# Value projections for two heads at a time: wider weight tiles, their loading, the token-major matmuls and the unit schedule

A Trainium2 kernel in Tile, reviewed for correctness before it was run.

## The reference

~~~python
import math
import jax, jax.numpy as jnp
from jax import lax
import numpy as np
D_MODEL = 1024
BATCH = 1
SEQ = 512
DEPTH = 2
N_A = DEPTH // 2
N_B = DEPTH - N_A
MIX_W = D_MODEL
MEM_W = D_MODEL
IN_W = MIX_W + MEM_W
POOL_WINDOWS = (2, 4, 8, 16)
N_POOL = len(POOL_WINDOWS)
POOL_C = MIX_W // N_POOL
DIFF_HEADS = 4
DIFF_HD = 128
DIFF_VD = 2 * DIFF_HD
Q_BLOCK = 128
SUBLN_EPS = 1e-5
ROPE_THETA = 500000.0
ROT_DIM = DIFF_HD // 4
N_MEM = 256
MEM_HEADS = 4
MEM_HD = MEM_W // MEM_HEADS
D_FF = ((8 * D_MODEL // 3 + 255) // 256) * 256
NORM_EPS = 1e-6
kernel_name = "yoco_pool_diffattn_memory_block"
def rmsnorm(x, g, eps=NORM_EPS):
    xf = x.astype(jnp.float32)
    y = xf * lax.rsqrt(jnp.mean(xf * xf, axis=-1, keepdims=True) + eps)
    return (y * g.astype(jnp.float32)).astype(x.dtype)
def rope_tables(seq_len):
    pos = jnp.arange(seq_len, dtype=jnp.float32)
    inv_freq = jnp.power(jnp.float32(ROPE_THETA), -jnp.arange(0, ROT_DIM, 2, dtype=jnp.float32) / ROT_DIM)
    ang = pos[:, None] * inv_freq[None, :]
    ang = jnp.concatenate([ang, ang], axis=-1)
    return jnp.cos(ang), jnp.sin(ang)
def apply_partial_rope(t, cos, sin):
    shp = (1, t.shape[1]) + (1,) * (t.ndim - 3) + (ROT_DIM,)
    c = cos.reshape(shp)
    s = sin.reshape(shp)
    tr = t[..., :ROT_DIM].astype(jnp.float32)
    half = ROT_DIM // 2
    rot = jnp.concatenate([-tr[..., half:], tr[..., :half]], axis=-1)
    return jnp.concatenate([(tr * c + rot * s).astype(t.dtype), t[..., ROT_DIM:]], axis=-1)
def multi_scale_pool(u, w_pool, scale):
    b, s, _ = u.shape
    uf = u.astype(jnp.float32).reshape(b, s, N_POOL, POOL_C)
    csum = lax.cumsum(uf, axis=1)
    t = jnp.arange(s)
    outs = []
    for g, w in enumerate(POOL_WINDOWS):
        cg = csum[:, :, g]
        lagged = jnp.pad(cg, ((0, 0), (w, 0), (0, 0)))[:, :s]
        cnt = jnp.minimum(t + 1, w).astype(jnp.float32)[None, :, None]
        outs.append((cg - lagged) / cnt - uf[:, :, g])
    pooled = jnp.stack(outs, axis=2).astype(u.dtype)
    y = jnp.einsum('bsgc,gce->bsge', pooled, w_pool).reshape(b, s, MIX_W)
    return y * scale
def shared_kv(h, g_kv, w_kv, cos, sin):
    b, s, _ = h.shape
    kv = rmsnorm(h, g_kv) @ w_kv
    k = kv[..., :DIFF_HEADS * 2 * DIFF_HD].reshape(b, s, DIFF_HEADS, 2, DIFF_HD)
    v = kv[..., DIFF_HEADS * 2 * DIFF_HD:].reshape(b, s, DIFF_HEADS, DIFF_VD)
    return apply_partial_rope(k, cos, sin), v
def diff_attention(zq, k, v, lq1, lk1, lq2, lk2, g_sub, lambda_init, cos, sin):
    b, s, _ = zq.shape
    q = apply_partial_rope(zq.reshape(b, s, DIFF_HEADS, 2, DIFF_HD), cos, sin)
    lam = (jnp.exp(jnp.sum(lq1.astype(jnp.float32) * lk1.astype(jnp.float32)))
           - jnp.exp(jnp.sum(lq2.astype(jnp.float32) * lk2.astype(jnp.float32)))
           + lambda_init)
    scale = DIFF_HD ** -0.5
    nblk = s // Q_BLOCK
    qb = q.reshape(b, nblk, Q_BLOCK, DIFF_HEADS, 2, DIFF_HD).transpose(1, 0, 2, 3, 4, 5)
    kpos = jnp.arange(s)
    def one_block(args):
        qi, bi = args
        qpos = bi * Q_BLOCK + jnp.arange(Q_BLOCK)
        sc = jnp.einsum('bqhcd,bkhcd->bhcqk', qi, k).astype(jnp.float32) * scale
        mask = kpos[None, :] <= qpos[:, None]
        sc = jnp.where(mask[None, None, None], sc, -jnp.inf)
        p = jax.nn.softmax(sc, axis=-1)
        a = p[:, :, 0] - lam * p[:, :, 1]
        return jnp.einsum('bhqk,bkhe->bqhe', a.astype(v.dtype), v)
    o = lax.map(one_block, (qb, jnp.arange(nblk)))
    o = o.transpose(1, 0, 2, 3, 4).reshape(b, s, DIFF_HEADS, DIFF_VD)
    o = rmsnorm(o, g_sub, SUBLN_EPS) * (1.0 - lambda_init)
    return o.reshape(b, s, MIX_W)
def memory_attention(zq, mem, g_mem, w_mem_kv):
    b, s, _ = zq.shape
    q = zq.reshape(b, s, MEM_HEADS, MEM_HD)
    kv = rmsnorm(mem, g_mem) @ w_mem_kv
    m = mem.shape[1]
    km = kv[..., :MEM_W].reshape(b, m, MEM_HEADS, MEM_HD)
    vm = kv[..., MEM_W:].reshape(b, m, MEM_HEADS, MEM_HD)
    sc = jnp.einsum('bshd,bmhd->bhsm', q, km).astype(jnp.float32) * (MEM_HD ** -0.5)
    p = jax.nn.softmax(sc, axis=-1)
    o = jnp.einsum('bhsm,bmhd->bshd', p.astype(vm.dtype), vm)
    return o.reshape(b, s, MEM_W)
def swiglu(x, w_gate, w_up, w_down):
    return (jax.nn.silu(x @ w_gate) * (x @ w_up)) @ w_down
def setup_inputs(seed: int = 0) -> dict:
    key = jax.random.key(seed)
    ks = jax.random.split(key, 24)
    f32 = jnp.float32
    def nrm(k, shape, fan_in):
        return jax.random.normal(k, shape, f32) * (fan_in ** -0.5)
    def gain(k, shape):
        return 1.0 + 0.02 * jax.random.normal(k, shape, f32)
    return {
        "x": jax.random.normal(ks[0], (BATCH, SEQ, D_MODEL), f32),
        "mem": jax.random.normal(ks[1], (BATCH, N_MEM, D_MODEL), f32),
        "w_in": nrm(ks[2], (DEPTH, D_MODEL, IN_W), D_MODEL),
        "w_out": nrm(ks[3], (DEPTH, IN_W, D_MODEL), IN_W),
        "g_mix": gain(ks[4], (DEPTH, D_MODEL)),
        "g_ffn": gain(ks[5], (DEPTH, D_MODEL)),
        "w_gate": nrm(ks[6], (DEPTH, D_MODEL, D_FF), D_MODEL),
        "w_up": nrm(ks[7], (DEPTH, D_MODEL, D_FF), D_MODEL),
        "w_down": nrm(ks[8], (DEPTH, D_FF, D_MODEL), D_FF),
        "g_mem": gain(ks[9], (DEPTH, D_MODEL)),
        "w_mem_kv": nrm(ks[10], (DEPTH, D_MODEL, 2 * MEM_W), D_MODEL),
        "pool_w": nrm(ks[11], (N_A, N_POOL, POOL_C, POOL_C), POOL_C),
        "pool_scale": 1.0 + 0.1 * jax.random.normal(ks[12], (N_A, MIX_W), f32),
        "g_kv": gain(ks[13], (D_MODEL,)),
        "w_kv": nrm(ks[14], (D_MODEL, DIFF_HEADS * 2 * DIFF_HD + DIFF_HEADS * DIFF_VD), D_MODEL),
        "lam_q1": 0.1 * jax.random.normal(ks[15], (N_B, DIFF_HD), f32),
        "lam_k1": 0.1 * jax.random.normal(ks[16], (N_B, DIFF_HD), f32),
        "lam_q2": 0.1 * jax.random.normal(ks[17], (N_B, DIFF_HD), f32),
        "lam_k2": 0.1 * jax.random.normal(ks[18], (N_B, DIFF_HD), f32),
        "g_subln": gain(ks[19], (N_B, DIFF_VD)),
        "g_final": gain(ks[20], (D_MODEL,)),
    }
def reference(x, mem, w_in, w_out, g_mix, g_ffn, w_gate, w_up, w_down, g_mem, w_mem_kv,
              pool_w, pool_scale, g_kv, w_kv, lam_q1, lam_k1, lam_q2, lam_k2, g_subln, g_final):
    cos, sin = rope_tables(x.shape[1])
    h = x
    k_sh = None
    v_sh = None
    for i in range(DEPTH):
        z = rmsnorm(h, g_mix[i]) @ w_in[i]
        z_mix = z[..., :MIX_W]
        z_memq = z[..., MIX_W:]
        if i < N_A:
            mix = multi_scale_pool(z_mix, pool_w[i], pool_scale[i])
        else:
            j = i - N_A
            lambda_init = 0.8 - 0.6 * math.exp(-0.3 * i)
            mix = diff_attention(z_mix, k_sh, v_sh, lam_q1[j], lam_k1[j], lam_q2[j], lam_k2[j],
                                 g_subln[j], lambda_init, cos, sin)
        mem_out = memory_attention(z_memq, mem, g_mem[i], w_mem_kv[i])
        h = h + jnp.concatenate([mix, mem_out], axis=-1) @ w_out[i]
        h = h + swiglu(rmsnorm(h, g_ffn[i]), w_gate[i], w_up[i], w_down[i])
        if i == N_A - 1:
            k_sh, v_sh = shared_kv(h, g_kv, w_kv, cos, sin)
    return rmsnorm(h, g_final)
_drawn_inputs = setup_inputs
def setup_inputs(seed=0):
    import zlib
    import numpy as np
    out = dict(_drawn_inputs(seed))
    spreads = {}
    factors = {'g_mix': 3.506,
     'g_ffn': 2.816,
     'g_mem': 8.0,
     'g_kv': 4.97,
     'g_subln': 8.0,
     'g_final': 2.945}
    for name, (base, spread) in spreads.items():
        noise = np.random.default_rng([zlib.crc32(name.encode()), seed]).standard_normal(out[name].shape)
        drawn = base * np.exp(spread * noise) if base else spread * noise
        out[name] = __import__('jax').numpy.asarray(drawn.astype(out[name].dtype))
    for name, factor in factors.items():
        out[name] = (out[name] * factor).astype(out[name].dtype)
    return out
~~~

## The kernel before

This version passed the check below.

~~~python
import math
from contextlib import ExitStack
import concourse.bass as bass
import concourse.tile as tile
from concourse import mybir
from concourse._compat import with_exitstack
F32 = mybir.dt.float32
F32R = mybir.dt.float32r
BF16 = mybir.dt.bfloat16
I32 = mybir.dt.int32
AF = mybir.ActivationFunctionType
ALU = mybir.AluOpType
AX = mybir.AxisListType
P = 128
D = 1024
S = 512
NM = 256
DFF = 2816
KD = D // P
KF = DFF // P
NT = S // P
HEADS = 4
HD = 128
WINDOWS = (2, 4, 8, 16)
NORM_EPS = 1e-6
SUBLN_EPS = 1e-5
LAMBDA_INIT = 0.8 - 0.6 * math.exp(-0.3 * 1)
G_MIX, G_FFN, G_MEM, G_KV, G_FINAL, G_POOL, G_SUB = 0, 16, 32, 48, 56, 64, 72
N_GAIN = 74
N_ACT = 54
N_TMP = 9
N_WR = 3
N_WH = 3
AHEAD = 2
R_SM = 6.6
R_T = 1.98
R_DP = 4.4
R_DS = 3.84
R_N = 3.78
R_X = 1.4
R_ROPE = 8.68
R_M = 5.5
R_F = 1.6
R_Q = 6.0
R_K = 1.2
R_0 = 27.5
R_A = 4.5
R_B = 3.0
R_N1 = 1.0
OUT = ((0, 1), (2, 3), (4, 5), (6,), (7,))
R_C = 4.5
SECOND = "Q0 k0 q0 k1 v0 q1* v1 Q1 k2 q2* Q2 k3 Q3 q3* v2 v3 K0 h0 h1 h2 V0 h3 h4 K1 V1 h5 K2 V2 K3 a0 a1 a2 V3 a3 h6 h7 b0 b1 b2 b3"
WARM = (256, 256, 256, 256)
FIRST = "q0 q1 k0 i0 i2 i1 o0 k1* v0 o1 v1 i3 o2 k2 q2* o3 k3 v2 q3* v3"
PARTS = 2
START = "x0 p0 x1 x2 x3 p1 x4 x5 s0 r0 x6 x7 s1 w3 r1 s2 s3 r2 r3 s4 s5 s6 s7"
class Pace:
    def __init__(self):
        self.now, self.due = 0.0, {}
    def at(self, event, delay=0.0):
        self.due[event] = self.now + delay
    def when(self, ready):
        return ready if isinstance(ready, float) else self.due.get(ready, math.inf)
    def run(self, tasks):
        tasks = [[t, self.now] for t in tasks]
        while tasks:
            task = next((t for t in tasks if self.when(t[1]) <= self.now), None)
            if task is None:
                self.now = min(self.when(t[1]) for t in tasks)
                assert self.now < math.inf
                continue
            task[1] = self.now
            step = next(task[0], None)
            if step is None:
                tasks.remove(task)
            elif step[0] == "pe":
                self.now += step[1]
                task[1] = self.now
            elif step[0] == "rest":
                task[1] = self.now + step[1]
            elif step[0] == "need":
                task[1] = step[1]
            else:
                tasks.insert(0, [step[1], self.now])
@with_exitstack
def trunk(ctx, tc, xT, memT, w_in, w_out, w_out1, w_gate, w_up, w_down, w_mk, w_mv, pool_w, w_k, w_v,
          gains, lams, c_ident, c_mask, c_rope, c_cnt, out):
    nc = tc.nc
    V, A = nc.vector, nc.scalar
    pace = Pace()
    first_loads = [True]
    const = ctx.enter_context(tc.tile_pool(name="const", bufs=1))
    res = ctx.enter_context(tc.tile_pool(name="res", bufs=1))
    act = ctx.enter_context(tc.tile_pool(name="act", bufs=N_ACT))
    big = ctx.enter_context(tc.tile_pool(name="big", bufs=2))
    wr = ctx.enter_context(tc.tile_pool(name="wr", bufs=N_WR))
    wh = ctx.enter_context(tc.tile_pool(name="wh", bufs=N_WH))
    wl = ctx.enter_context(tc.tile_pool(name="wl", bufs=N_WH))
    tmp = ctx.enter_context(tc.tile_pool(name="tmp", bufs=N_TMP))
    sml = ctx.enter_context(tc.tile_pool(name="sml", bufs=8))
    st = ctx.enter_context(tc.tile_pool(name="st", bufs=2))
    ps_mm = ctx.enter_context(tc.tile_pool(name="ps_mm", bufs=4, space=bass.MemoryType.PSUM))
    ps_sc = ctx.enter_context(tc.tile_pool(name="ps_sc", bufs=2, space=bass.MemoryType.PSUM))
    ps_tr = ctx.enter_context(tc.tile_pool(name="ps_tr", bufs=2, space=bass.MemoryType.PSUM))
    def at(name="a"):
        return act.tile([P, S], F32R, tag="a", name=name)
    def bt(name="b"):
        return big.tile([P, 4, S], F32R, tag="b", name=name)
    def tt(name="t"):
        return tmp.tile([P, S], F32, tag="t", name=name)
    def mmps(name="mm"):
        return ps_mm.tile([P, S], F32, tag="mm", name=name)
    def trps(name="tr"):
        return ps_tr.tile([P, S], F32, tag="tr", name=name)
    def small(n, name):
        return sml.tile([P, n], F32, tag=f"s{n}", name=name)
    f = lambda ap: ap.bitcast(F32)
    def mm(ps, l, r, start, stop):
        tc.keep_in_program_order(nc.tensor.matmul(ps, lhsT=l, rhs=r, start=start, stop=stop))
    def tr(out, in_):
        tc.keep_in_program_order(nc.tensor.transpose(out=out, in_=in_, identity=ident))
    def group(ps, terms, first=True, last=True):
        n = len(terms)
        for i, (l, r) in enumerate(terms):
            mm(ps, l, r, first and i == 0, last and i == n - 1)
            if i % 6 == 5 or i == n - 1:
                yield "pe", (i % 6 + 1) * r.shape[-1] / 2370
    def three(whi, wlo, xhi, xlo):
        return [(whi, xhi), (whi, xlo), (wlo, xhi)]
    def queued(ins):
        if first_loads[0]:
            tc.keep_in_program_order(ins)
    def split(src, hi, lo, scale=None):
        if scale is None:
            queued(A.copy(out=hi, in_=src))
            queued(V.tensor_tensor(out=lo, in0=src, in1=f(hi), op=ALU.subtract))
        else:
            queued(A.activation(out=hi, in_=src, func=AF.Copy, scale=scale))
            queued(V.scalar_tensor_tensor(out=lo, in0=src, scalar=scale, in1=f(hi), op0=ALU.mult, op1=ALU.subtract))
    plan, loaded, used = [], [], [0]
    def w_tiles(kt, cols):
        return (wr.tile([P, kt, cols], F32, tag="w", name="raw"), wh.tile([P, kt, cols], F32R, tag="w", name="whi"),
                wl.tile([P, kt, cols], F32R, tag="w", name="wlo"))
    def load_part(src, tiles, ks):
        raw, hi, lo = [t[:, ks, :] for t in tiles]
        nc.sync.dma_start(out=raw, in_=src[:, ks, :])
        split(raw, hi, lo)
    def load_w(src, kt, cols):
        tiles = w_tiles(kt, cols)
        load_part(src, tiles, slice(0, kt))
        return tiles[1:]
    def load_to(n):
        while len(loaded) < min(n, len(plan)):
            loaded.append(load_w(*plan[len(loaded)]))
    def weights():
        used[0] += 1
        load_to(used[0] + AHEAD)
        return loaded[used[0] - 1]
    def unit(loads, go, need=None):
        plan.extend(loads)
        return go, need
    def stream(units):
        for go, need in units:
            if need is not None:
                yield "need", need
            yield from go()
    g_sb = const.tile([P, N_GAIN], F32, name="g_sb")
    nc.scalar.dma_start(out=g_sb, in_=gains)
    def gain(base, k):
        return g_sb[:, base + k:base + k + 1]
    h = [res.tile([P, S], F32, tag=f"h{k}", name=f"h{k}") for k in range(KD)]
    ident = const.tile([P, P], F32, name="ident")
    ident_b = const.tile([P, P], BF16, name="ident_b")
    ones_d = const.tile([P, 2], F32, name="ones_d")
    V.memset(ones_d, 1.0 / D)
    A.copy(out=small(2, "warm"), in_=ones_d)
    idle = tt("idle")
    V.memset(idle, 0.0)
    for n in WARM:
        mm(trps("warm")[:, :n], idle[:, :P], idle[:, :n], True, True)
    class Sums:
        def __init__(self, n=S):
            self.n, self.first, self.acc = n, None, None
        def add(self, t):
            sq = tt("sq")[:, :self.n]
            queued(A.activation(out=sq, in_=t, func=AF.Square))
            if self.first is None:
                self.first = sq
            elif self.acc is None:
                self.acc = tt("acc")[:, :self.n]
                queued(V.tensor_tensor(out=self.acc, in0=self.first, in1=sq, op=ALU.add))
            else:
                queued(V.tensor_tensor(out=self.acc, in0=self.acc, in1=sq, op=ALU.add))
    def columns(acc, n, width, eps, name, more=None):
        ps = trps("ps_st")
        for i in range(n):
            tr(ps[:, i * P:(i + 1) * P], acc[:, i * P:(i + 1) * P])
        v, t = small(n, "var"), small(n, "nt")
        y = sml.tile([P, n], F32, tag=f"r{n}", name=name)
        V.tensor_reduce(out=v, in_=ps[:, :n * P].rearrange("p (n t) -> p n t", n=n), axis=AX.X, op=ALU.add)
        if more is None:
            V.tensor_scalar(out=v, in0=v, scalar1=1.0 / width, scalar2=eps, op0=ALU.mult, op1=ALU.add)
        else:
            V.scalar_tensor_tensor(out=v, in0=v, scalar=1.0 / width, in1=more, op0=ALU.mult, op1=ALU.add)
        V.tensor_scalar(out=y.bitcast(I32), in0=v.bitcast(I32), scalar1=-0.5, scalar2=float(0x5F3759DF),
                        op0=ALU.mult, op1=ALU.add)
        for _ in range(3):
            V.tensor_tensor(out=t, in0=v, in1=y, op=ALU.mult)
            V.scalar_tensor_tensor(out=t, in0=t, scalar=-0.5, in1=y, op0=ALU.mult, op1=ALU.mult)
            V.scalar_tensor_tensor(out=y, in0=t, scalar=1.5, in1=y, op0=ALU.add, op1=ALU.mult)
        return y
    def rows(cols, n):
        ps = trps("ps_row")
        for i in range(n):
            tr(ps[:, i * P:(i + 1) * P], cols[:, i:i + 1].broadcast_to([P, P]))
        return ps[:, :n * P]
    def norm_rows(sums, n, rest, event, dst, cols=None):
        yield "rest", rest
        y = columns(sums.acc, n, D, NORM_EPS, "rc")
        if cols is not None:
            V.tensor_copy(out=cols, in_=y)
        yield "pe", 0.4
        yield "rest", R_C
        A.copy(out=dst, in_=rows(y, n))
        pace.at(event, 1.0)
        yield "pe", 0.4
    class Norm:
        def __init__(self, base):
            self.base, self.xs, self.sums = base, ([], []), Sums()
        def __call__(self, k):
            x_split(self.base, k, self.xs)
            self.sums.add(h[k])
    def x_split(base, k, xs):
        a, b = at(f"xh{k}"), at(f"xl{k}")
        split(h[k], a, b, gain(base, k))
        xs[0].append(a)
        xs[1].append(b)
    def tile_of(src, kt=KD):
        return [(src[:, ks:min(ks + KD, kt), :], min(KD, kt - ks), P) for ks in range(0, kt, KD)]
    def proj(ps, xs, kt=KD):
        for ks in range(0, kt, KD):
            n = min(KD, kt - ks)
            whi, wlo = weights()
            terms = []
            for k in range(n):
                terms += three(whi[:, k, :], wlo[:, k, :], xs[0][ks + k], xs[1][ks + k])
            yield from group(ps, terms, ks == 0, ks + n == kt)
    m_row = const.tile([P, NM], F32, name="m_row")
    m_col = const.tile([P, NM // P], F32, name="m_col")
    mem_x, mem_k, mem_v, mem_q = {}, {}, {}, {}
    mo = {0: [], 1: []}
    def mem_load(j):
        t = tt("memraw")
        nc.sync.dma_start(out=t.rearrange("p (k m) -> p k m", k=2), in_=memT[:, 2 * j:2 * j + 2, :])
        return t
    def mem_split(l, j, raw, ms):
        a, b = at("mh"), at("ml")
        for i in range(2):
            sl = slice(i * NM, (i + 1) * NM)
            split(raw[:, sl], a[:, sl], b[:, sl], gain(G_MEM + 8 * l, 2 * j + i))
            ms[0].append(a[:, sl])
            ms[1].append(b[:, sl])
    def mem_keys(l, n, need=None):
        def go():
            ps = mmps("mk") if l or n else ps_sc.tile([P, S], F32, tag="sc", name="mk")
            for i in range(2):
                yield from proj(ps[:, i * NM:(i + 1) * NM], mem_x[l])
            yield "spawn", leave(ps, at("mkh"), at("mkl"))
        def leave(ps, kh, kl):
            yield "need", "m_row"
            t = tt("mk32")
            three_d = lambda ap: ap.rearrange("p (i m) -> p i m", i=2)
            V.tensor_tensor(out=three_d(t), in0=three_d(ps), in1=m_row.unsqueeze(1).broadcast_to([P, 2, NM]), op=ALU.mult)
            split(t, kh, kl)
            mem_k[l, n] = kh, kl
            pace.at(("mk", l, n), 2.5)
        return unit(tile_of(w_mk[l, 2 * n]) + tile_of(w_mk[l, 2 * n + 1]), go, need)
    def token_major(src, xs, nt, cols, store, event, after):
        def go():
            w = [weights() for _ in range(2)]
            x, out = xs(), []
            for t2 in range(nt // 2):
                ps = mmps("v")
                a, b = at("vh"), at("vl")
                for m in range(2):
                    t = 2 * t2 + m
                    tk = slice(t * P, (t + 1) * P)
                    o = slice(m * 256, (m + 1) * 256)
                    terms = []
                    for k in range(KD):
                        whi, wlo = w[k // 4]
                        terms += three(x[0][k][:, tk], x[1][k][:, tk], whi[:, k % 4, :], wlo[:, k % 4, :])
                    yield from group(ps[:, o], terms)
                out.append((a, b))
                yield "spawn", leave(ps, t2, out)
        def leave(ps, t2, out):
            yield "need", after
            a, b = out[t2]
            for m in range(2):
                t = 2 * t2 + m
                o = slice(m * 256, (m + 1) * 256)
                split(ps[:, o], a[:, o], b[:, o], cols[:, t:t + 1])
            if t2 == nt // 2 - 1:
                store[event[1:]] = out
                pace.at(event, 2.0)
        return unit([(src[c], 4, 256) for c in range(2)], go)
    def mem_values(l, n):
        return token_major(w_mv[l, n], lambda: mem_x[l], 2, m_col, mem_v, ("mv", l, n), "m_row")
    def mem_queries(l, n, xs, need=None, at_once=False):
        def go():
            mem_q[l, n] = []
            if at_once:
                w = [weights() for _ in range(2)]
                pss = [mmps("mq") for _ in range(2)]
                x = xs()
                for k in range(KD):
                    for ps, (whi, wlo) in zip(pss, w):
                        yield from group(ps, three(whi[:, k, :], wlo[:, k, :], x[0][k], x[1][k]), k == 0, k == KD - 1)
            for i in range(2):
                if not at_once:
                    ps = mmps("mq")
                    yield from proj(ps, xs())
                a, b = at("mqh"), at("mql")
                split(pss[i] if at_once else ps, a, b)
                mem_q[l, n].append((a, b))
            pace.at(("mq", l, n), 2.0)
        return unit(tile_of(w_in[l, KD + 2 * n]) + tile_of(w_in[l, KD + 2 * n + 1]), go, need)
    def mem_chain(l, scales):
        for n in range(HEADS):
            yield "need", ("mk", l, n)
            yield "need", ("mq", l, n)
            yield "need", ("rb0", "rb1")[l]
            pos, neg = scales()
            kh, kl = mem_k[l, n]
            q = mem_q[l, n]
            probs = []
            for pair in range(NT // 2):
                ps = ps_sc.tile([P, 2, NM], F32, tag="sc", name="msc")
                for j in range(2):
                    sl = slice((2 * pair + j) * P, (2 * pair + j + 1) * P)
                    terms = []
                    for i in range(2):
                        kk = slice(i * NM, (i + 1) * NM)
                        terms += three(q[i][0][:, sl], q[i][1][:, sl], kh[:, kk], kl[:, kk])
                    yield from group(ps[:, j, :], terms)
                c = slice(2 * pair, 2 * pair + 2)
                mx, sm = small(2, "mx"), small(2, "sm")
                V.tensor_reduce(out=mx, in_=ps, axis=AX.X, op=ALU.max)
                V.tensor_tensor(out=mx, in0=mx, in1=neg[:, c], op=ALU.mult)
                p = tt("mp").rearrange("p (j m) -> p j m", j=2)
                for j in range(2):
                    A.activation(out=p[:, j, :], in_=ps[:, j, :], func=AF.Exp, bias=mx[:, j:j + 1],
                                 scale=pos[:, 2 * pair + j:2 * pair + j + 1], accum_out=sm[:, j:j + 1])
                V.reciprocal(out=sm, in_=sm)
                for j in range(2):
                    V.tensor_scalar_mul(p[:, j, :], p[:, j, :], sm[:, j:j + 1])
                probs.append(p)
            pace.at(("ms", l, n))
            t = bt("mpt")
            for pair, p in enumerate(probs):
                yield "rest", (R_SM, 1.0)[pair]
                ps = trps("mtr").rearrange("p (m j t) -> p m j t", m=2, j=2)
                for m in range(2):
                    for j in range(2):
                        tr(ps[:, m, j, :], p[:, j, m * P:(m + 1) * P])
                yield "pe", 0.5
                sl = slice(pair * NM, (pair + 1) * NM)
                split(ps.rearrange("p m j t -> p m (j t)"), t[:, 0:2, sl], t[:, 2:4, sl])
            yield "rest", R_T
            yield "need", ("mv", l, n)
            (vh, vl), = mem_v[l, n]
            for i in range(2):
                ps = mmps("mo")
                terms = []
                for m in range(2):
                    sl = slice(m * 256 + i * P, m * 256 + (i + 1) * P)
                    terms += three(vh[:, sl], vl[:, sl], t[:, m, :], t[:, 2 + m, :])
                yield from group(ps, terms)
                a, b = at("moh"), at("mol")
                split(ps, a, b)
                mo[l].append((a, b))
            pace.at(("mo", l, n), 2.0)
    def out_tile(src, j, tiles, need=None, after=None):
        def go():
            t = tiles()
            ps = mmps("wo")
            yield from proj(ps, ([a for a, _ in t], [b for _, b in t]))
            V.tensor_tensor(out=h[j], in0=ps, in1=h[j], op=ALU.add)
            if after is not None:
                after(j)
        return unit(tile_of(src[j]), go, need)
    def out_pair(src, jj, tiles, need=None, after=None):
        def go():
            t = tiles()
            whi, wlo = weights()
            for i in range(2):
                j = 2 * jj + i
                ps = mmps("wo")
                sl = slice(i * P, (i + 1) * P)
                terms = []
                for k in range(4):
                    terms += three(whi[:, k, sl], wlo[:, k, sl], *t[k])
                yield from group(ps, terms)
                V.tensor_tensor(out=h[j], in0=ps, in1=h[j], op=ALU.add)
                if after is not None:
                    after(j)
        return unit([(src[jj], 4, 256)], go, need)
    def ffn_up(l, norm, rb, hid):
        stock = []
        def one(j):
            def go():
                if j == 0:
                    big_h, big_l = bt("hidh"), bt("hidl")
                    for i in range(4):
                        stock.append((big_h[:, i, :], big_l[:, i, :]))
                pg, pu = mmps("gate"), mmps("up")
                yield from proj(pg, norm.xs)
                t1 = tt("t1")
                yield "spawn", gate(pg, t1, ("gate", l, j))
                yield from proj(pu, norm.xs)
                a, b = stock[j] if j < 4 else (at("hh"), at("hl"))
                hid[0].append(a)
                hid[1].append(b)
                yield "spawn", leave(pu, t1, a, b)
            def leave(pu, t1, a, b):
                yield "need", ("gate", l, j)
                t2 = tt("t2")
                V.tensor_tensor(out=t2, in0=pu, in1=rb[l], op=ALU.mult)
                V.tensor_tensor(out=t2, in0=t1, in1=t2, op=ALU.mult)
                split(t2, a, b)
            return unit(tile_of(w_gate[l, j]) + tile_of(w_up[l, j]), go)
        def gate(pg, t1, event):
            yield "need", ("rbf", l)
            V.tensor_tensor(out=t1, in0=pg, in1=rb[l], op=ALU.mult)
            A.activation(out=t1, in_=t1, func=AF.Silu)
            pace.at(event)
        return [one(j) for j in range(KF)]
    def ffn_down(l, hid, after, n_tiles=KD):
        def one(j):
            def go():
                ps = mmps("down")
                yield from proj(ps, hid, KF)
                V.tensor_tensor(out=h[j], in0=ps, in1=h[j], op=ALU.add)
                after(j)
            return unit(tile_of(w_down[l, j], KF), go)
        return [one(j) for j in range(n_tiles)]
    mix0 = {}
    zs = {}
    cnt = const.tile([P, 16], F32, name="cnt")
    def pool_in(g):
        w = WINDOWS[g]
        def go():
            pss = []
            for i in range(2):
                ps = mmps("z")
                yield from proj(ps, norm0.xs)
                pss.append(ps)
            yield "spawn", leave(pss)
        def leave(pss):
            yield "need", "rb0"
            zs[g] = []
            for ps in pss:
                u = tt("u")
                V.tensor_tensor(out=u, in0=ps, in1=rb0, op=ALU.mult)
                s, d = u, 1
                while d < w:
                    n = tt("win")
                    V.tensor_tensor(out=n[:, d:], in0=s[:, d:], in1=s[:, :S - d], op=ALU.add)
                    A.copy(out=n[:, :d], in_=s[:, :d])
                    s, d = n, 2 * d
                o = tt("pooled")
                V.scalar_tensor_tensor(out=o[:, w:], in0=s[:, w:], scalar=1.0 / w, in1=u[:, w:],
                                       op0=ALU.mult, op1=ALU.subtract)
                V.tensor_tensor(out=o[:, :w], in0=s[:, :w], in1=cnt[:, :w], op=ALU.mult)
                V.tensor_tensor(out=o[:, :w], in0=o[:, :w], in1=u[:, :w], op=ALU.subtract)
                a, b = at("ph"), at("pl")
                split(o, a, b)
                zs[g].append((a, b))
            pace.at(("z", g), 5.0)
        return unit(tile_of(w_in[0, 2 * g]) + tile_of(w_in[0, 2 * g + 1]), go)
    def pool_out(g):
        def go():
            whi, wlo = weights()
            mix0[g] = []
            for e in range(2):
                ps = mmps("py")
                sl = slice(e * P, (e + 1) * P)
                terms = []
                for c in range(2):
                    terms += three(whi[:, c, sl], wlo[:, c, sl], *zs[g][c])
                yield from group(ps, terms)
                a, b = at("mixh"), at("mixl")
                split(ps, a, b, gain(G_POOL, 2 * g + e))
                mix0[g].append((a, b))
        return unit([(pool_w[g], 2, 2 * P)], go, ("z", g))
    diff_q, diff_k, diff_v = {}, {}, {}
    mix1 = []
    rope = const.tile([64, 2, S], F32, name="rope")
    swap = [(i + 16) % 32 for i in range(32)]
    scale = HD ** -0.5
    def roped(srcs, rb=None):
        ts = []
        for ps in srcs:
            t = tt("r32")
            if rb is None:
                A.copy(out=t, in_=ps)
            else:
                V.tensor_tensor(out=t, in0=ps, in1=rb, op=ALU.mult)
            ts.append(t)
        g, r = tt("rg"), tt("rs")
        A.copy(out=g[:32, :], in_=ts[0][:32, :])
        A.copy(out=g[32:64, :], in_=ts[1][32:64, :])
        V.stream_shuffle(out=r[:64, :], in_=g[:64, :], mask=swap)
        V.tensor_tensor(out=r[:64, :], in0=r[:64, :], in1=rope[:, 1, :], op=ALU.mult)
        V.tensor_tensor(out=g[:64, :], in0=g[:64, :], in1=rope[:, 0, :], op=ALU.mult)
        out = []
        for c, t in enumerate(ts):
            sl = slice(32 * c, 32 * c + 32)
            V.tensor_tensor(out=t[sl, :], in0=g[sl, :], in1=r[sl, :], op=ALU.add)
            a, b = at("rh"), at("rl")
            split(t, a, b)
            out.append((a, b))
        return out
    def diff_qk(src, n, xs, store, event, rb=None, need=None):
        def go():
            pss = []
            for c in range(2):
                ps = mmps("qk")
                yield from proj(ps, xs())
                pss.append(ps)
            store[n] = roped(pss, rb)
            pace.at((event, n), R_ROPE)
        return unit(tile_of(src[2 * n]) + tile_of(src[2 * n + 1]), go, need)
    def diff_values(n):
        return token_major(w_v[n], lambda: xk, NT, rc1, diff_v, ("dv", n), "rb1")
    def diff_scores(n, probs, s0):
        yield "need", ("dk", n)
        yield "need", ("dq", n)
        for i in range(NT):
            w_ = (i + 1) * P
            w = max(w_, 256)
            qs = slice(i * P, (i + 1) * P)
            mx, s1 = small(2, "dmx"), small(1, "s1")
            pr = []
            for c in range(2):
                ps = ps_sc.tile([P, S], F32, tag="sc", name="dsc")
                (qh, ql), (kh, kl) = diff_q[n][c], diff_k[n][c]
                for z, (l_, r_) in enumerate(three(qh[:, qs], ql[:, qs], kh[:, :w], kl[:, :w])):
                    mm(ps[:, :w], l_, r_, z == 0, False)
                mm(ps[:, i * P:w_], ident_b, mask_b, False, True)
                yield "pe", 3 * w / 2370 + 0.06
                V.tensor_reduce(out=mx[:, c:c + 1], in_=ps[:, :w_], axis=AX.X, op=ALU.max)
                V.tensor_tensor(out=mx[:, c:c + 1], in0=mx[:, c:c + 1], in1=neg1[:, 1, i:i + 1], op=ALU.mult)
                p = tt("dp")
                A.activation(out=p[:, :w_], in_=ps[:, :w_], func=AF.Exp, bias=mx[:, c:c + 1],
                             scale=pos1[:, 1, i:i + 1], accum_out=s0[:, i:i + 1] if c == 0 else s1)
                pr.append(p)
            V.reciprocal(out=s1, in_=s1)
            V.scalar_tensor_tensor(out=s1, in0=s1, scalar=neg_lam, in1=s0[:, i:i + 1], op0=ALU.mult, op1=ALU.mult)
            V.scalar_tensor_tensor(out=pr[0][:, :w_], in0=pr[1][:, :w_], scalar=s1, in1=pr[0][:, :w_],
                                   op0=ALU.mult, op1=ALU.add)
            probs.append(pr[0])
            pace.at(("dp", n, i), R_DP)
            if i == 0:
                pace.at(("ds", n))
            yield "rest", R_DS
    def diff_chain():
        for n in range(HEADS):
            s0, probs = small(NT, "s0"), []
            yield "spawn", diff_scores(n, probs, s0)
            yield "need", ("ds", n)
            ah, al = bt("ath"), bt("atl")
            V.memset(f(ah[:, 3, 256:384]), 0.0)
            V.memset(f(al[:, 3, 256:384]), 0.0)
            for i in range(NT):
                yield "need", ("dp", n, i)
                ps = trps("dtr").rearrange("p (j t) -> p j t", j=NT)
                for j in range(i + 1):
                    tr(ps[:, j, :], probs[i][:, j * P:(j + 1) * P])
                yield "pe", 0.11 * (i + 1)
                sl = slice(i * P, (i + 1) * P)
                split(ps[:, :i + 1, :], ah[:, :i + 1, sl], al[:, :i + 1, sl])
            yield "rest", R_T
            yield "need", ("dv", n)
            v = diff_v[n,]
            o32, sq = [], []
            for e in range(2):
                ps = mmps("do")
                for j in range(NT):
                    lo_ = min(j * P, 256)
                    vh, vl = v[j // 2]
                    col = slice((j % 2) * 256 + e * P, (j % 2) * 256 + (e + 1) * P)
                    yield from group(ps[:, lo_:], three(vh[:, col], vl[:, col], ah[:, j, lo_:], al[:, j, lo_:]),
                                     j == 0, j == NT - 1)
                o = tt("o32")
                A.copy(out=o, in_=ps)
                s = tt("osq")
                A.activation(out=s, in_=o, func=AF.Square)
                o32.append(o)
                sq.append(s)
            V.tensor_tensor(out=sq[0], in0=sq[0], in1=sq[1], op=ALU.add)
            yield "spawn", sub_norm(n, o32, sq[0], s0)
    def sub_norm(n, o32, acc, s0):
        yield "rest", 3.0
        e0 = small(NT, "e0")
        V.scalar_tensor_tensor(out=e0, in0=s0, scalar=SUBLN_EPS, in1=s0, op0=ALU.mult, op1=ALU.mult)
        y = columns(acc, NT, 2 * HD, None, "rco", more=e0)
        yield "pe", 0.1
        yield "rest", R_N
        ro = rows(y, NT)
        yield "pe", 0.4
        for e in range(2):
            V.scalar_tensor_tensor(out=o32[e], in0=o32[e], scalar=g_sub[:, e:e + 1], in1=ro, op0=ALU.mult, op1=ALU.mult)
            a, b = at("dh"), at("dl")
            split(o32[e], a, b)
            mix1.append((a, b))
        pace.at(("mix", n), 3.0)
    norm0, norm1, xk = Norm(G_MIX), Norm(G_MIX + 8), ([], [])
    norm_f = [Norm(G_FFN), Norm(G_FFN + 8)]
    rbf = {}
    hids = [([], []), ([], [])]
    half = [Sums(NM) for _ in range(2)]
    rb0 = st.tile([P, S], F32, tag="rb", name="rb0")
    x0, x1 = lambda: norm0.xs, lambda: norm1.xs
    first = []
    kinds = {"q": lambda n, need: mem_queries(0, n, x0, need, not first), "k": lambda n, need: mem_keys(0, n, need),
             "v": lambda n, need: mem_values(0, n), "i": lambda n, need: pool_in(n), "o": lambda n, need: pool_out(n)}
    for step in FIRST.split():
        n = int(step[1])
        first.append(kinds[step[0]](n, ("ms", 0, n - 1) if step[2:] == "*" else "mem" if step == "k0" else None))
    first += [out_tile(w_out[0], j, lambda: [t for g in range(4) for t in mix0[g]]) for j in range(KD)]
    first += [out_tile(w_out[1], j, lambda: mo[0], ("mo", 0, 3), norm_f[0]) for j in range(KD)]
    feed0 = ffn_up(0, norm_f[0], rbf, hids[0]) + ffn_down(0, hids[0], norm1)
    rc1 = const.tile([P, NT], F32, name="rc1")
    rb1 = st.tile([P, S], F32, tag="rb", name="rb1")
    def resplit():
        yield "need", ("dq", 3)
        for k in range(KD):
            x_split(G_KV, k, xk)
            yield "rest", R_X
        pace.at("xk")
    second = []
    kinds = {"q": lambda n, need: mem_queries(1, n, x1, need), "k": lambda n, need: mem_keys(1, n, need),
             "v": lambda n, need: mem_values(1, n), "Q": lambda n, need: diff_qk(w_in[1], n, x1, diff_q, "dq"),
             "K": lambda n, need: diff_qk(w_k, n, lambda: xk, diff_k, "dk", rb1, ("ds", n - 1) if n else "xk"),
             "V": lambda n, need: diff_values(n), "h": lambda n, need: out_tile(w_out[2], n, lambda: mo[1], ("mo", 1, 3)),
             "a": lambda n, need: out_pair(w_out1[0], n, lambda: mix1[:4], ("mix", 1)),
             "b": lambda n, need: out_pair(w_out1[1], n, lambda: mix1[4:], ("mix", 3), norm_f[1])}
    for step in SECOND.split():
        n = int(step[1])
        second.append(kinds[step[0]](n, ("ms", 1, n - 1) if step[2:] == "*" else None))
    eps = const.tile([P, 1], F32, name="eps")
    V.memset(eps, NORM_EPS)
    def after(j):
        for i in range(2):
            hj = h[j][:, i * NM:(i + 1) * NM]
            half[i].add(hj)
            if j < KD - 1:
                A.activation(out=hj, in_=hj, func=AF.Copy, scale=gain(G_FINAL, j))
        if j == 2:
            A.activation(out=small(2, "warm"), in_=half[0].acc[:, :2], func=AF.Sqrt)
    def final(i):
        yield "rest", R_F
        n = NM // P
        ps = trps("ps_st")
        for t in range(n):
            mm(ps[:, 2 * t:2 * t + 2], half[i].acc[:, t * P:(t + 1) * P], ones_d, True, True)
        yield "pe", 0.1
        y = small(n, "rf")
        A.activation(out=y, in_=ps[:, 0:2 * n:2], func=AF.Sqrt, bias=eps)
        V.reciprocal(out=y, in_=y)
        yield "rest", R_N1
        rf = rows(y, n)
        sl = slice(i * NM, (i + 1) * NM)
        for g, ks in enumerate(OUT):
            o = tt("out").rearrange("p (k t) -> p k t", k=2)
            for j, k in enumerate(ks):
                if k < KD - 1:
                    V.tensor_tensor(out=o[:, j, :], in0=h[k][:, sl], in1=rf, op=ALU.mult)
                else:
                    V.scalar_tensor_tensor(out=o[:, j, :], in0=h[k][:, sl], scalar=gain(G_FINAL, k), in1=rf,
                                           op0=ALU.mult, op1=ALU.mult)
            (nc.sync, nc.scalar)[g % 2].dma_start(out=out[:, ks[0]:ks[-1] + 1, sl], in_=o[:, :len(ks), :])
    def last_tile():
        w = [weights() for _ in range(3)]
        terms = []
        for k in range(KF):
            whi, wlo = w[k // KD]
            terms += three(whi[:, k % KD, :], wlo[:, k % KD, :], hids[1][0][k], hids[1][1][k])
        for i in range(2):
            sl = slice(i * NM, (i + 1) * NM)
            ps = mmps("down")
            yield from group(ps[:, :NM], [(l_, r_[:, sl]) for l_, r_ in terms])
            V.tensor_tensor(out=h[KD - 1][:, sl], in0=ps[:, :NM], in1=h[KD - 1][:, sl], op=ALU.add)
            half[i].add(h[KD - 1][:, sl])
            yield "spawn", final(i)
    feed1 = ffn_up(1, norm_f[1], rbf, hids[1]) + ffn_down(1, hids[1], after, KD - 1)
    feed1 += [unit(tile_of(w_down[1, KD - 1], KF), last_tile)]
    raw, mem_x[0] = [], ([], [])
    m_sums = Sums()
    mask_b = const.tile([P, P], BF16, name="mask_b")
    neg_lam = const.tile([P, 1], F32, name="neg_lam")
    g_sub = const.tile([P, 2], F32, name="g_sub")
    def x_in():
        for step in START.split():
            n = int(step[1])
            if step[0] == "p":
                if n == 0:
                    pair = [w_tiles(*p[1:]) for p in plan[:2]]
                    loaded.extend(t[1:] for t in pair)
                m = KD // PARTS
                for (src, *_), t in zip(plan, pair):
                    load_part(src, t, slice(n * m, (n + 1) * m))
            elif step[0] == "w":
                load_to(n)
            elif step[0] == "x":
                nc.sync.dma_start(out=h[n], in_=xT[:, n, :])
                x_split(G_MIX, n, norm0.xs)
            elif step[0] == "r":
                raw.append(mem_load(n))
            elif step[0] == "s":
                norm0.sums.add(h[n])
        first_loads[0] = False
        nc.sync.dma_start(out=ident, in_=c_ident)
        nc.sync.dma_start(out=cnt, in_=c_cnt)
        yield "spawn", norm_rows(norm0.sums, NT, R_0, "rb0", rb0, rc0)
        yield "rest", R_A
        for j in range(KD // 2):
            mem_split(0, j, raw[j], mem_x[0])
            m_sums.add(raw[j])
            yield "rest", R_B
        acc = m_sums.acc
        V.tensor_tensor(out=acc[:, :NM], in0=acc[:, :NM], in1=acc[:, NM:], op=ALU.add)
        pace.at("mem")
        yield "spawn", norm_rows(m_sums, NM // P, R_M, "m_row", m_row, m_col)
        yield "rest", 20.0
        lam_in = tt("lam_in").rearrange("p (a b) -> p a b", a=4)
        nc.sync.dma_start(out=lam_in, in_=lams.broadcast_to([P, 4, HD]))
        nc.sync.dma_start(out=rope, in_=c_rope)
        mask32 = tt("mask32")
        nc.sync.dma_start(out=mask32[:, :P], in_=c_mask)
        V.tensor_copy(out=ident_b, in_=ident)
        V.tensor_copy(out=mask_b, in_=mask32[:, :P])
        lp = tt("lp")[:, :2 * HD].rearrange("p (a b) -> p a b", a=2)
        V.tensor_tensor(out=lp, in0=lam_in[:, 0:4:2, :], in1=lam_in[:, 1:4:2, :], op=ALU.mult)
        ls = const.tile([P, 2], F32, name="ls")
        V.tensor_reduce(out=ls, in_=lp, axis=AX.X, op=ALU.add)
        A.activation(out=ls, in_=ls, func=AF.Exp)
        V.scalar_tensor_tensor(out=neg_lam, in0=ls[:, 1:2], scalar=-LAMBDA_INIT, in1=ls[:, 0:1], op0=ALU.add, op1=ALU.subtract)
        V.tensor_scalar_mul(g_sub, g_sb[:, G_SUB:G_SUB + 2], 1.0 - LAMBDA_INIT)
    rc0 = const.tile([P, NT], F32, name="rc0")
    pos0, neg0 = const.tile([P, NT], F32, name="pos0"), const.tile([P, NT], F32, name="neg0")
    def scales0():
        V.tensor_scalar_mul(pos0, rc0, 1.0 / 16)
        V.tensor_scalar_mul(neg0, rc0, -1.0 / 16)
        return pos0, neg0
    pace.run([x_in(), mem_chain(0, scales0), stream(first)])
    rbf[0] = st.tile([P, S], F32, tag="rb", name="rbf0")
    pace.run([norm_rows(norm_f[0].sums, NT, 4.0, ("rbf", 0), rbf[0]), stream(feed0)])
    mem_x[1] = [], []
    for j in range(KD // 2):
        mem_split(1, j, mem_load(j), mem_x[1])
    pos1 = const.tile([P, 2, NT], F32, name="pos1")
    neg1 = const.tile([P, 2, NT], F32, name="neg1")
    made = []
    def scales1():
        if not made:
            for i, s in enumerate((1.0 / 16, scale)):
                V.tensor_scalar_mul(pos1[:, i, :], rc1, s)
                V.tensor_scalar_mul(neg1[:, i, :], rc1, -s)
            made.append(1)
        return pos1[:, 0, :], neg1[:, 0, :]
    pace.run([norm_rows(norm1.sums, NT, 4.0, "rb1", rb1, rc1), mem_chain(1, scales1), diff_chain(), resplit(), stream(second)])
    rbf[1] = st.tile([P, S], F32, tag="rb", name="rbf1")
    pace.run([norm_rows(norm_f[1].sums, NT, 4.0, ("rbf", 1), rbf[1]), stream(feed1)])
def _constants():
    import numpy as np
    ident = np.eye(P, dtype=np.float32)
    mask = np.where(np.arange(P)[None, :] <= np.arange(P)[:, None], 0.0, -1e30).astype(np.float32)
    rot = HD // 4
    inv = np.power(np.float32(500000.0), -np.arange(0, rot, 2, dtype=np.float32) / np.float32(rot)).astype(np.float32)
    ang = (np.arange(S, dtype=np.float32)[:, None] * inv[None, :]).astype(np.float32)
    c, s = np.cos(ang).T, np.sin(ang).T
    rope = np.stack([np.concatenate([c, c] * 2), np.concatenate([-s, s] * 2)], axis=1).astype(np.float32)
    cnt = np.broadcast_to((1.0 / np.arange(1, 17)).astype(np.float32), (P, 16))
    return {"c_ident": ident, "c_mask": mask, "c_rope": rope, "c_cnt": cnt}
def _laid_out(i):
    import numpy as np
    a = {k: np.asarray(v) for k, v in i.items()}
    def feature(x):
        return x.T.reshape(-1, P, x.shape[0]).transpose(1, 0, 2)
    def blocks(w, cols=P):
        *lead, k, n = w.shape
        w = w.reshape(*lead, k // P, P, n // cols, cols)
        m = len(lead)
        return w.transpose(*range(m), m + 2, m + 1, m, m + 3)
    def wide(w, kt, cols):
        *lead, k, n = w.shape
        m = len(lead)
        w = w.reshape(*lead, k // (kt * P), kt, P, n // cols, cols)
        return w.transpose(*range(m), m + 3, m, m + 2, m + 1, m + 4)
    def moved(w):
        w = w.reshape(w.shape[0], HEADS, 2, 4, HD // 4)
        return np.concatenate([w[:, :, :1], w[:, :, 1:, [1, 0, 2, 3]]], axis=2).reshape(w.shape[0], -1)
    w_in = np.stack([a["w_in"][0], np.concatenate([moved(a["w_in"][1][:, :D]), a["w_in"][1][:, D:]], axis=1)])
    w_out = a["w_out"].reshape(2, 2, D, D)
    g = np.concatenate(
        [a[n].reshape(-1, P).T for n in ("g_mix", "g_ffn", "g_mem", "g_kv", "g_final", "pool_scale", "g_subln")], axis=1
    )
    return {
        "xT": feature(a["x"][0]),
        "memT": feature(a["mem"][0]),
        "w_in": blocks(w_in),
        "w_out": blocks(np.stack([w_out[0, 0], w_out[0, 1], w_out[1, 1]])),
        "w_out1": wide(w_out[1, 0], 4, 2 * P).swapaxes(0, 1),
        "w_gate": blocks(a["w_gate"]),
        "w_up": blocks(a["w_up"]),
        "w_down": blocks(a["w_down"]),
        "w_mk": blocks(a["w_mem_kv"][:, :, :D]),
        "w_mv": wide(a["w_mem_kv"][:, :, D:], 4, 2 * P),
        "pool_w": a["pool_w"][0].reshape(4, 2, P, 2 * P).transpose(0, 2, 1, 3),
        "w_k": blocks(moved(a["w_kv"][:, :D])),
        "w_v": wide(a["w_kv"][:, D:], 4, 2 * P),
        "gains": g,
        "lams": np.stack([a[n][0] for n in ("lam_q1", "lam_k1", "lam_q2", "lam_k2")])[None],
    }
def kernel(**inputs):
    import numpy as _np
    import concourse.bacc as _bacc
    from concourse.bass_utils import run_bass_kernel_spmd as _run
    nc = _bacc.Bacc("TRN2", target_bir_lowering=False, num_devices=1)
    arrays, args = {}, []
    for name, v in {**_laid_out(inputs), **_constants()}.items():
        v = _np.ascontiguousarray(v)
        arrays[f"in_{name}"] = v
        args.append(nc.dram_tensor(f"in_{name}", v.shape, mybir.dt.from_np(v.dtype), kind="ExternalInput").ap())
    out = nc.dram_tensor("out_0", (P, KD, S), F32, kind="ExternalOutput").ap()
    with tile.TileContext(nc) as tc:
        trunk(tc, *args, out)
    r = _run(nc, [arrays], core_ids=[0])
    got = _np.asarray(r.results[0]["out_0"])
    return _np.ascontiguousarray(got.transpose(2, 1, 0).reshape(1, S, D))
~~~

## The change

The token-major value projections, for memory attention and for differential attention, now compute two heads in one unit. Each matmul streams 512 weight columns against a 128-token stationary tile and fills a whole PSUM bank, so the stationary operand is loaded half as often. Weights arrive as four tiles of two k-blocks by 512 columns, gathered from two head blocks by one DMA each, and every token tile leaves PSUM in one full-width split. The unit lists `FIRST` and `SECOND` drop the odd-numbered value units and move some of the remaining steps.

~~~diff
--- before.py
+++ after.py
@@ -48,11 +48,11 @@
 R_B = 3.0
 R_N1 = 1.0
 OUT = ((0, 1), (2, 3), (4, 5), (6,), (7,))
 R_C = 4.5
-SECOND = "Q0 k0 q0 k1 v0 q1* v1 Q1 k2 q2* Q2 k3 Q3 q3* v2 v3 K0 h0 h1 h2 V0 h3 h4 K1 V1 h5 K2 V2 K3 a0 a1 a2 V3 a3 h6 h7 b0 b1 b2 b3"
+SECOND = "Q0 k0 q0 k1 v0 q1* Q1 k2 q2* Q2 k3 Q3 q3* v2 K0 h0 h1 h2 V0 h3 K1 h4 K2 V2 K3 a0 a1 h5 a2 a3 h6 h7 b0 b1 b2 b3"
 WARM = (256, 256, 256, 256)
-FIRST = "q0 q1 k0 i0 i2 i1 o0 k1* v0 o1 v1 i3 o2 k2 q2* o3 k3 v2 q3* v3"
+FIRST = "q0 q1 k0 i0 i2 i1 o0 k1* v0 o1 i3 o2 k2 q2* o3 k3 v2 q3*"
 PARTS = 2
 START = "x0 p0 x1 x2 x3 p1 x4 x5 s0 r0 x6 x7 s1 w3 r1 s2 s3 r2 r3 s4 s5 s6 s7"
 class Pace:
     def __init__(self):
@@ -142,9 +142,14 @@
         return (wr.tile([P, kt, cols], F32, tag="w", name="raw"), wh.tile([P, kt, cols], F32R, tag="w", name="whi"),
                 wl.tile([P, kt, cols], F32R, tag="w", name="wlo"))
     def load_part(src, tiles, ks):
         raw, hi, lo = [t[:, ks, :] for t in tiles]
-        nc.sync.dma_start(out=raw, in_=src[:, ks, :])
+        if len(src.shape) == 4:
+            n, _, k, c = src.shape
+            nc.sync.dma_start(out=raw.rearrange("p k c -> p (k c)").rearrange("p (h k c) -> p h k c", h=n, k=k),
+                              in_=src.rearrange("h p k c -> p h k c"))
+        else:
+            nc.sync.dma_start(out=raw, in_=src[:, ks, :])
         split(raw, hi, lo)
     def load_w(src, kt, cols):
         tiles = w_tiles(kt, cols)
         load_part(src, tiles, slice(0, kt))
@@ -274,39 +279,35 @@
             split(t, kh, kl)
             mem_k[l, n] = kh, kl
             pace.at(("mk", l, n), 2.5)
         return unit(tile_of(w_mk[l, 2 * n]) + tile_of(w_mk[l, 2 * n + 1]), go, need)
-    def token_major(src, xs, nt, cols, store, event, after):
+    def token_major(src, n, xs, nt, cols, store, kind, after):
         def go():
-            w = [weights() for _ in range(2)]
+            w = [weights() for _ in range(4)]
+            w = [[a.rearrange("p k (h c) -> p (k h) c", h=2).rearrange("p (h k) c -> p h k c", h=2) for a in pair] for pair in w]
             x, out = xs(), []
-            for t2 in range(nt // 2):
+            for t in range(nt):
                 ps = mmps("v")
                 a, b = at("vh"), at("vl")
-                for m in range(2):
-                    t = 2 * t2 + m
-                    tk = slice(t * P, (t + 1) * P)
-                    o = slice(m * 256, (m + 1) * 256)
-                    terms = []
-                    for k in range(KD):
-                        whi, wlo = w[k // 4]
-                        terms += three(x[0][k][:, tk], x[1][k][:, tk], whi[:, k % 4, :], wlo[:, k % 4, :])
-                    yield from group(ps[:, o], terms)
+                tk = slice(t * P, (t + 1) * P)
+                terms = []
+                for k in range(KD):
+                    whi, wlo = [a_[:, :, k % 2, :] for a_ in w[k // 2]]
+                    terms += three(x[0][k][:, tk], x[1][k][:, tk], whi, wlo)
+                yield from group(ps, terms)
                 out.append((a, b))
-                yield "spawn", leave(ps, t2, out)
-        def leave(ps, t2, out):
+                yield "spawn", leave(ps, t, out)
+        def leave(ps, t, out):
             yield "need", after
-            a, b = out[t2]
-            for m in range(2):
-                t = 2 * t2 + m
-                o = slice(m * 256, (m + 1) * 256)
-                split(ps[:, o], a[:, o], b[:, o], cols[:, t:t + 1])
-            if t2 == nt // 2 - 1:
-                store[event[1:]] = out
-                pace.at(event, 2.0)
-        return unit([(src[c], 4, 256) for c in range(2)], go)
+            split(ps, *out[t], cols[:, t:t + 1])
+            if t == nt - 1:
+                for i in range(2):
+                    store[kind[1:] + (n + i,)] = [[x_[:, i * 256:(i + 1) * 256] for x_ in ab] for ab in out]
+                    pace.at(kind + (n + i,), 2.0)
+        loads = [(src[n:n + 2, q // 2, :, (q % 2) * 2:(q % 2) * 2 + 2, :], 2, 512) for q in range(4)]
+        return unit(loads, go)
     def mem_values(l, n):
-        return token_major(w_mv[l, n], lambda: mem_x[l], 2, m_col, mem_v, ("mv", l, n), "m_row")
+        return token_major(w_mv[l], n, lambda: mem_x[l], 2, m_col, mem_v, ("mv", l), "m_row")
     def mem_queries(l, n, xs, need=None, at_once=False):
         def go():
             mem_q[l, n] = []
             if at_once:
@@ -367,14 +368,15 @@
                 sl = slice(pair * NM, (pair + 1) * NM)
                 split(ps.rearrange("p m j t -> p m (j t)"), t[:, 0:2, sl], t[:, 2:4, sl])
             yield "rest", R_T
             yield "need", ("mv", l, n)
-            (vh, vl), = mem_v[l, n]
+            v = mem_v[l, n]
             for i in range(2):
                 ps = mmps("mo")
                 terms = []
                 for m in range(2):
-                    sl = slice(m * 256 + i * P, m * 256 + (i + 1) * P)
+                    vh, vl = v[m]
+                    sl = slice(i * P, (i + 1) * P)
                     terms += three(vh[:, sl], vl[:, sl], t[:, m, :], t[:, 2 + m, :])
                 yield from group(ps, terms)
                 a, b = at("moh"), at("mol")
                 split(ps, a, b)
@@ -531,9 +533,9 @@
             store[n] = roped(pss, rb)
             pace.at((event, n), R_ROPE)
         return unit(tile_of(src[2 * n]) + tile_of(src[2 * n + 1]), go, need)
     def diff_values(n):
-        return token_major(w_v[n], lambda: xk, NT, rc1, diff_v, ("dv", n), "rb1")
+        return token_major(w_v, n, lambda: xk, NT, rc1, diff_v, ("dv",), "rb1")
     def diff_scores(n, probs, s0):
         yield "need", ("dk", n)
         yield "need", ("dq", n)
         for i in range(NT):
@@ -587,10 +589,10 @@
             for e in range(2):
                 ps = mmps("do")
                 for j in range(NT):
                     lo_ = min(j * P, 256)
-                    vh, vl = v[j // 2]
-                    col = slice((j % 2) * 256 + e * P, (j % 2) * 256 + (e + 1) * P)
+                    vh, vl = v[j]
+                    col = slice(e * P, (e + 1) * P)
                     yield from group(ps[:, lo_:], three(vh[:, col], vl[:, col], ah[:, j, lo_:], al[:, j, lo_:]),
                                      j == 0, j == NT - 1)
                 o = tt("o32")
                 A.copy(out=o, in_=ps)
~~~

## The check

The check is the build for the chip, then a run in the instruction-level simulator with its race detector on. The run must end, and the outputs must be finite and agree with the reference within bounds. The ways it can end:

A. it passes
B. a data race: two accesses to the same memory (SBUF, PSUM or DRAM) that nothing orders, a PSUM bank conflict among them
C. a semaphore race: a wait that different increments can meet, or an increment or clear that is not ordered with a wait and can change what the wait sees
D. deadlock or hang: instructions wait on each other for ever, whether the build finds the cycle, the simulator stops, or the run times out
E. NaN or inf turns up in an output or on the way
F. wrong values: finite, but they differ from the reference by more than the check allows
G. a read of memory that was never written or still holds another tile's data, or an access out of bounds
H. the build refuses the kernel: no space, an operand or instruction that the hardware rules do not allow, or a check of the builder such as low-precision accumulation
I. the chip stops the program with an error

## The review, before the run

**Weight slots (highest risk).** `token_major` now begins with `w = [weights() for _ in range(4)]`. Each entry is a tile from `wh` and one from `wl`, both tag "w". Those pools have `bufs=N_WH`, and `N_WH = 3` is untouched by the diff.

Call the four tiles W0 to W3. The reads run as `for t in range(nt)` outside and `for k in range(KD)` inside, through `w[k // 2]`. Token tile 0 reads W0, W0, W1, W1, W2, W2, W3, W3, and then token tile 1 starts again at W0. `nt` is 2 for memory values and `NT` = 4 for differential values, so every tile is read again after W3's first use.

- W0, W1 and W2 fill the three slots. The first write of W3 is the split's `A.copy(out=hi, ...)`, and it needs W0's slot.
- W0 is released only after its last reader, the k = 1 matmuls of the last token tile.
- `mm` wraps each matmul in `tc.keep_in_program_order`. W0's last read therefore stands behind token tile 0's k = 6 and 7 matmuls, which read W3.

So W3's write waits for W0's release, W0's release waits for a later matmul, and that matmul waits for W3. No freedom in the schedule opens this cycle, since the tiles of the tag are first written in code order. The first `v0` unit in `FIRST` already contains it.

The earlier code held two tiles across tokens. `last_tile` holds exactly three across its two halves, which is the limit. `AHEAD = 2` adds later tiles but is not needed for the cycle. The raw pool `wr` is harmless because only the splits read it.

A fourth buffer in both pools would cost 8 KiB per partition. The pools already take about 198 KiB before constants: `act` 108, `big` 16, weights 36, `tmp` 18, `res` 16, `st` 4. The Trainium skill's SBUF page gives about 208 KiB usable.

**DMA layout.** `w_mv[l]` and `w_v` are both (4, 2, 128, 4, 256). The slice gives (h, p, k, c) = (2, 128, 2, 256). The destination is laid out as h·512 + k·256 + c. The source merges k and c, which leaves three dimensions. Safe.

**Weight view.** `"p k (h c) -> p (k h) c"` and then `"p (h k) c -> p h k c"` recovers that same layout. The moving operand is [128, 2, 256] into a [128, 512] bank: 512 fp32, one bank. A builder check on the rank mismatch is a small doubt. It would show while the code is traced, before scheduling.

**Pace events.** `kind + (n + i,)` yields `("mv", l, n)` and `("dv", n)`, as the consumers name them. `v0` and `v2` cover all heads. `v0` precedes `q2*`, which needs head 1's scores and so head 0's values. `V0` and `V2` precede the `a` and `b` units that need the mixes. No missing event was found.

**Stored values.** `out` holds one (hi, lo) pair per token tile, sliced by head. `v[m]` and `v[j]` index token tiles, and `slice(i * P, ...)` or `slice(e * P, ...)` picks the feature half. Correct. The number of `act` tiles is unchanged: four per two heads for memory and eight per two heads for differential.

**PSUM.** One accumulation group fills each `mmps("v")` bank, with `start` only on its first matmul and `stop` on its last. The four "mm" banks are freed by the spawned `leave`, whose event `m_row` or `rb1` does not depend on these units. Safe.

**Pacing.** `r.shape[-1]` is now 256 for a 512-column matmul, so the pace clock undercounts. This affects the order of emission, not the values.

**Numerics.** The three-product split and the column scale `cols[:, t:t + 1]` are unchanged.

**Races.** Tile derives the ordering from tile accesses, and the change adds no manual synchronisation.

The least trust goes to the four weight tiles held across the token loop with three slots.

A 6%, B 1%, C 1%, D 82%, E 1%, F 2%, G 1%, H 5%, I 1%.
Forecast: D.

## The result

The version deadlocked.

~~~text
DeadlockException: Deadlock detected!
Tile whi_982 (needed by I-985, InstTensorCopy from kernel.py::135) is waiting for a slot of tag 'w' of pool 'wh' (bufs=3); all of that tag's slots are held by whi_910, whi_940, whi_976.
Tile raw_1057 (needed by I-1060, InstDMACopy from kernel.py::151) is waiting for a slot of tag 'w' of pool 'wr' (bufs=3); all of that tag's slots are held by raw_981, raw_987, raw_993.
If the tiles on a line above must be live at the same time, raise bufs= for their tag or give some of them another tag.
  line 840, in kernel: with tile.TileContext(nc) as tc:
~~~

## Why

**The lines.** `token_major` now opens with `w = [weights() for _ in range(4)]`, and its loops run `for t in range(nt)` outside `for k in range(KD)`, reading `w[k // 2]`. Every token tile sweeps all four weight tiles, so all four must be live together. The pools `wh` and `wl` still have `bufs=N_WH`, and `N_WH = 3`.

**Which tiles.** Call the four W0 to W3. `weights()` loads `AHEAD = 2` tiles beyond the one it returns, so W0 and W1 are loaded during the unit before. The unit's four calls then load W2, W3 and two tiles of later units.

The tool's numbers fit this if tiles and instructions share one counter. A load takes six numbers (three tiles, DMA, copy, subtract), and a projection of one weight tile takes 24 matmuls.

- From whi_910, the rest of the load and 24 matmuls lead to raw_939 and whi_940. This is the two-projection unit `k1*`, which stands before `v0` in `FIRST`.
- Another 24 matmuls and six numbers for the `leave` of `mem_keys` and the two `act` tiles passed to it lead to raw_975 and whi_976.
- raw_981, raw_987 and raw_993 then follow six apart, with no matmul between.

So whi_910, whi_940 and whi_976 are W0, W1 and W2, and whi_982 is W3. I-985 is the `A.copy` in `split`.

**Code order.** The last load ends at 998. Token tile 0 takes a PSUM tile, two `act` tiles and 24 matmuls, numbered 1002 to 1025. Two split instructions follow. Token tile 1's matmuls are 1031 to 1054, its split is 1055 and 1056, and raw_1057 comes next, as the message has it. The order is:

1. I-985 writes W3.
2. The k = 6 and 7 matmuls of token tile 0, 1020 to 1025, read W3.
3. The k = 0 and 1 matmuls of token tile 1, 1031 to 1036, read W0 for the last time.

I-985 waits for the slot of W0, W1 or W2. The earliest release, W0's, waits for step 3. `mm` wraps matmuls in `tc.keep_in_program_order`, which puts step 3 after step 2, and step 2 waits for I-985.

**The second line follows from the first.** raw_981 is W3's raw tile, which cannot be released because its split is stuck. raw_987 and raw_993 belong to the loads ahead, whose `whi` tiles come after whi_982 in the same tag. raw_1057 finds all three `wr` slots taken. Raising `N_WR` would not help. `wl` has the same shortage but is not named; its subtract also reads the unwritten `whi`.

**Repair (none is shown).** The smallest is `N_WH = 4` for `wh` and `wl` (not run). It breaks the cycle, because W3 gets its own slot and the later loads are not read by this unit.

It costs 8 KiB per partition. The large pools take about 198 KiB, and the constants and small tiles add about 8. With 8 more, the sum passes the roughly 208 KiB that the skill's SBUF page calls usable. At least about 6 KiB must therefore come from elsewhere, for instance the 8 KiB of `N_ACT` from 54 to 50 (not run). Whether `act` can spare them is not settled.

Putting k outermost would also free W0 early, but the differential unit would then hold all four "mm" banks while other chains ask for them (not run).

**Not involved.** The four-dimensional DMA, the `rearrange` views, the 512-column matmuls, the renamed events and the consumer slices play no part in the cycle. The build stopped before any value was computed, so their correctness is not shown.

## On a chip

No program reaches the chip, because the build stops while allocating slots. The cycle is in the kernel's own dependencies: with three buffers W3 cannot be written before reads that stand behind its own, and the Trainium skill's page on debugging hangs names an unsatisfiable set of dependencies as a usual cause of a kernel hang. A hang on silicon itself was not run.

## The review in hindsight

The review named the fault and chose the right letter. The deciding step was to list the reads in loop order ("Token tile 0 reads W0, W0, W1, W1, W2, W2, W3, W3, and then token tile 1 starts again at W0"), set four live tiles against `N_WH = 3`, and close the cycle with the program order that `mm` imposes. It also placed the cycle in the first `v0` unit, which the tile numbers bear out.

Two remarks stopped short. "The raw pool `wr` is harmless because only the splits read it" is right about the cause, but the message has a second line for `wr`: a raw tile is held for as long as its split is stuck, so the shortage spreads there.

The space sum ended at "about 198 KiB before constants". Adding the constants, chiefly `rope` at 4 KiB and `m_row` at 1 KiB, would have shown that a fourth buffer in both pools does not fit without taking space from another pool.

## What to carry to other kernels

When a change makes a loop hold more tiles of one tag, count the newest one together with every older one that is read again after the newest one's first read, and compare that with `bufs`. An outer loop that sweeps all the tiles on each trip keeps every one of them live until the last trip, and an engine kept in program order cannot run that later read early. In a deadlock report with several lines, look for the line that explains the others before raising any `bufs`, then add up SBUF per partition, constants included.
